# Batched product of two transposed fp32 matrices through bf16 matmuls

A Trainium2 kernel in Tile, and a series of changes to it. Each change is traced through the code, then its result is given.

For 16 batches of 512 × 512 operands the kernel computes `out = a.T @ b.T` with both inputs cast to bf16. SP loads each batch of `a` into one of four `a_sb` buffers and each pair of batches of `b` into one of three `b_sb` buffers; ACT casts `a` into `a_bf` and DVE casts `b` into `b_bf`. PE transposes `b_bf` into `bt_ps` as fp32 words that hold two bf16 values each, DVE copies them, one batch to each, into `bt_sb[0]` and `bt_sb[1]`, and PE multiplies into `o_ps[0]` and `o_ps[1]`. DVE and ACT copy those to `o_sb`, and ACT and SP store them. PE's `Fori` loop makes 8 trips of two batches and consumes its go semaphores by decrement in `take`, while SP, DVE and ACT wait on rising counts such as `b_in`, `a_in`, `turned` and `summed`.

## The reference

~~~python
import numpy as np
def setup_inputs():
    batch, m, k, n = 16, 512, 512, 512
    return {
        "a": np.random.randn(batch, k, m).astype(np.float32),
        "b": np.random.randn(batch, n, k).astype(np.float32),
    }
def reference(a: np.ndarray, b: np.ndarray) -> np.ndarray:
    return np.matmul(a.transpose(0, 2, 1), b.transpose(0, 2, 1)).astype(np.float32)
import numpy as _np_drawn
_drawn = setup_inputs
def setup_inputs():
    _np_drawn.random.seed(27415084)
    return _drawn()
~~~

## The kernel

This version passes the check below.

~~~python
from contextlib import ExitStack
import concourse.bass as bass
import concourse.tile as tile
from concourse import bass_utils, mybir
from concourse.masks import make_identity
from concourse._compat import with_exitstack
@with_exitstack
def kernel_body(
    ctx: ExitStack,
    tc: tile.TileContext,
    a: bass.AP,
    b: bass.AP,
    out: bass.AP,
):
    nc = tc.nc
    P = 128
    B, K, M = a.shape
    _, N, _ = b.shape
    KO = K // P
    KJ = KO // 2
    MO = M // P
    NR = 2 * N // P
    assert B % 2 == 0 and B > 8
    f32 = mybir.dt.float32
    cdt = mybir.dt.bfloat16
    a_v = a.rearrange("b (ki ko) m -> b ki ko m", ko=KO)
    b_v = b.rearrange("(p g) (ni r) k -> p (g ni) r k", g=2, r=NR)
    out_v = out.rearrange("b (mi mo) n -> b mi mo n", mo=MO)
    LOADS = 4
    PAIRS = 3
    OUTS = 5
    LAG = 3
    TAIL = 3
    H = B // 2
    STORED = H - (H - OUTS) + 1
    stored = tc.alloc_semaphore("stored")
    all_stored = nc.sync.alloc_register("all_stored")
    with tc.tile_critical():
        sb = lambda name, shape, dt: ctx.enter_context(nc.sbuf_tensor(name, shape, dt))
        ps = lambda name, shape, dt: ctx.enter_context(nc.psum_tensor(name, shape, dt))
        sem = tc.alloc_semaphore
        a_sb = [sb(f"a_sb{s}", [P, KO, M], f32) for s in range(LOADS)]
        b_sb = [sb(f"b_sb{s}", [P, NR, K], f32) for s in range(PAIRS)]
        o_sb = [sb(f"o_sb{s}", [P, 2, MO, N], f32) for s in range(OUTS)]
        a_bf = [sb(f"a_bf{s}", [P, KO, M], cdt) for s in range(2)]
        b_bf = sb("b_bf", [P, NR, K], cdt)
        bt_sb = [sb(f"bt_sb{s}", [P, KJ, N], f32) for s in range(2)]
        identity = sb("identity", [P, P], f32)
        bt_ps = ps("bt_ps", [P, KJ, NR, P], f32)
        o_ps = [ps(f"o_ps{s}", [P, MO // 2, N], f32) for s in range(2)]
        a_in = [sem(f"a_in{s}") for s in range(LOADS)]
        b_in = [sem(f"b_in{s}") for s in range(PAIRS)]
        o_out = [sem(f"o_out{s}") for s in range(OUTS)]
        turned = sem("turned")
        summed = sem("summed")
        last_go = sem("last_go")
        half_go = sem("half_go")
        id_go = sem("id_go")
        bc_go = sem("bc_go")
        bt_go = sem("bt_go")
        ac_go = sem("ac_go")
        od_go = sem("od_go")
        oa_go = sem("oa_go")
        def store(eng, j, part=slice(0, 2)):
            eng.dma_start(
                out_v[2 * j + part.start:2 * j + part.stop].rearrange("b p mo n -> p b mo n"),
                o_sb[j % OUTS][:, part],
            ).then_inc(o_out[j % OUTS] if j + OUTS < H else stored, 16)
        def run_sp(sp):
            for i in range(B):
                for p in ([0] if i == 0 else [(i + 1) // 2] if i % 2 and i + 1 < B else []):
                    if p >= PAIRS:
                        sp.wait_ge(turned, p - PAIRS + 1)
                    sp.dma_start(b_sb[p % PAIRS][:], b_v[p]).then_inc(b_in[p % PAIRS], 16)
                s, use = i % LOADS, i // LOADS
                if use:
                    sp.wait_ge(summed, MO * (i - LOADS) + 1)
                if i % 2 == 0 and i // 2 >= OUTS:
                    sp.wait_ge(o_out[i // 2 % OUTS], 16 * (i // 2 // OUTS))
                sp.dma_start(a_sb[s][:], a_v[i]).then_inc(a_in[s], 16)
            for j in range(H - TAIL, H - 1):
                sp.wait_ge(summed, MO * (2 * j + 2) + 3)
                store(sp, j)
            sp.wait_ge(summed, MO * (B - 1) + 1)
            sp.wait_ge(half_go, 1)
            store(sp, H - 1, slice(0, 1))
            sp.wait_ge(last_go, 3)
            store(sp, H - 1, slice(1, 2))
            sp.reg_mov(all_stored, 16 * STORED)
        def run_pool(pool):
            pool.sem_inc(od_go, 1)
            pool.sem_inc(oa_go, 1)
            pool.memset(identity[:], 0.0).then_inc(id_go, 1)
            pool.wait_ge(id_go, 1)
            pool.affine_select(
                out=identity[:],
                in_=identity[:],
                compare_op=mybir.AluOpType.not_equal,
                fill=1.0,
                base=0,
                pattern=[[-1, P]],
                channel_multiplier=1,
            ).then_inc(id_go, 1)
        def cast_a(act, i):
            s = i % LOADS
            act.wait_ge(a_in[s], 16 * (i // LOADS + 1))
            act.copy(a_bf[i % 2][:], a_sb[s][:]).then_inc(ac_go, 1)
        def copy_out(eng, i, rm, go):
            q = rm if isinstance(rm, int) else rm.stop - 1
            eng.wait_ge(summed, MO * i + q + 1)
            copy = eng.copy if eng is nc.scalar else eng.tensor_copy
            h = q // 2
            p = rm - 2 * h if isinstance(rm, int) else slice(None)
            copy(o_sb[i // 2 % OUTS][:, i % 2, rm, :], o_ps[h][:, p, :]).then_inc(go, 1)
        def run_dve(dve):
            def cast_b(p, h):
                n = 3 if h and p + 1 == H else 1
                r = slice(h * NR // 2, (h + 1) * NR // 2)
                dve.wait_ge(b_in[p % PAIRS], 16 * (p // PAIRS + 1))
                dve.tensor_copy(b_bf[:, r, :], b_sb[p % PAIRS][:, r, :]).then_inc(bc_go, n)
            def turn(p, g):
                if g == 0:
                    dve.wait_ge(turned, p + 1)
                dve.tensor_copy(
                    bt_sb[g][:].rearrange("p j (ni r) -> p j ni r", r=NR),
                    bt_ps[:].rearrange("p j r (g ni) -> p g j ni r", g=2)[:, g],
                ).then_inc(bt_go, 1)
            cast_b(0, 0)
            cast_b(0, 1)
            turn(0, 0)
            for p in range(H):
                if p + 1 < H:
                    cast_b(p + 1, 0)
                copy_out(dve, 2 * p, slice(0, 2), od_go)
                turn(p, 1)
                if p + 1 < H:
                    cast_b(p + 1, 1)
                    copy_out(dve, 2 * p + 1, slice(0, 2), od_go)
                    turn(p + 1, 0)
            copy_out(dve, B - 1, slice(0, 2), last_go)
        def run_act(act):
            cast_a(act, 0)
            for i in range(B - 1):
                cast_a(act, i + 1)
                copy_out(act, i, slice(2, 4), oa_go)
                j, odd = divmod(i - LAG, 2)
                if odd and 0 <= j < H - TAIL:
                    store(act, j)
            act.drain().then_inc(half_go, 1)
            copy_out(act, B - 1, 2, last_go)
            copy_out(act, B - 1, 3, last_go)
        def run_pe(pe):
            def take(s, n=1):
                pe.wait_ge(s, n).then_inc(s, -n)
            def turn(h):
                take(bc_go)
                w = b_bf[:].bitcast(f32).rearrange("p r (pk j) -> p r j pk", j=KJ)
                for j in range(KJ):
                    for r in range(h * NR // 2, (h + 1) * NR // 2):
                        last = pe.transpose(bt_ps[:, j, r, :], w[:, r, j, :], identity[:])
                if h:
                    last.then_inc(turned, 1)
            def half(x, h):
                a_r = a_bf[x][:].rearrange("p rk (pm rm) -> p rk rm pm", rm=MO)
                bt_h = bt_sb[x][:].bitcast(cdt).rearrange("p j (n h) -> p j h n", h=2)
                if h == 0:
                    if x == 0:
                        take(bt_go)
                    take(ac_go)
                take((od_go, oa_go)[h])
                for q in range(2):
                    for rk in range(KO):
                        last = pe.matmul(
                            o_ps[h][:, q, :],
                            a_r[:, rk, 2 * h + q, :],
                            bt_h[:, rk // 2, rk % 2, :],
                            start=(rk == 0),
                            stop=(rk == KO - 1),
                        )
                    last.then_inc(summed, 1)
            pe.wait_ge(id_go, 2)
            turn(0)
            turn(1)
            with pe.Fori(0, H) as _i:
                half(0, 0)
                half(0, 1)
                take(bt_go)
                turn(0)
                half(1, 0)
                turn(1)
                half(1, 1)
        run_sp(nc.sync)
        run_pool(nc.gpsimd)
        run_dve(nc.vector)
        run_act(nc.scalar)
        run_pe(nc.tensor)
    nc.sync.wait_ge(stored, nc.sync.snap(all_stored))
_INS = ['a', 'b']
_OUTS = [((16, 512, 512), 'float32')]
def kernel(**inputs):
    import numpy as _np
    import concourse.bacc as _bacc
    import concourse.tile as _tile
    from concourse import mybir as _mybir
    from concourse.bass_utils import run_bass_kernel_spmd as _run
    nc = _bacc.Bacc("TRN2", target_bir_lowering=False, num_devices=1)
    arrays, args = {}, []
    for name in _INS:
        a = _np.ascontiguousarray(inputs[name])
        if a.dtype.kind in "iu":
            a = a.astype(_np.int64)
        arrays[f"in_{name}_dram"] = a
        args.append(nc.dram_tensor(f"in_{name}_dram", a.shape, _mybir.dt.from_np(a.dtype), kind="ExternalInput").ap())
    for i, (shape, dtype) in enumerate(_OUTS):
        dt = _mybir.dt.from_np(_np.dtype(dtype))
        args.append(nc.dram_tensor(f"out_{i}_dram", shape, dt, kind="ExternalOutput").ap())
    with _tile.TileContext(nc) as tc:
        kernel_body(tc, *args)
    r = _run(nc, [arrays], core_ids=[0])
    got = tuple(r.results[0][f"out_{i}_dram"] for i in range(len(_OUTS)))
    return got[0]
~~~

## The check

Each version is built for the chip and then run in the instruction-level simulator with its race detector on. The run must end, and the outputs must be finite and agree with the reference within bounds. A version can fail by a data race (a PSUM bank conflict among them), a semaphore race, a deadlock, NaN or inf, wrong values, a read of memory that it has not written, or a refusal by the build. The simulator fills memory that was never written with NaN and refuses most reads of bytes that still belong to an earlier tile. Tile gives a tile its slot at its first write; tiles of one tag take their slots in the order in which the code first writes them, while other ready work may be reordered; a deadlock over slots is found when the kernel is built.

## Change 1, to the kernel above

~~~diff
--- before.py
+++ after.py
@@ -81,8 +81,7 @@
             for j in range(H - TAIL, H - 1):
                 sp.wait_ge(summed, MO * (2 * j + 2) + 3)
                 store(sp, j)
-            sp.wait_ge(summed, MO * (B - 1) + 1)
-            sp.wait_ge(half_go, 1)
+            sp.wait_ge(summed, MO * (B - 1) + 3)
             store(sp, H - 1, slice(0, 1))
             sp.wait_ge(last_go, 3)
             store(sp, H - 1, slice(1, 2))
~~~

Before storing the first half of the last pair, SP now waits for `summed` to reach `MO * (B - 1) + 3`, in place of the lower count together with `half_go`. Two things are to be checked: whether that count implies that both DVE's and ACT's copies of batch `B - 2` into `o_sb` have finished, and whether nothing still depends on a wait for `half_go`.

`summed` rises once per `q` of each `half`, four times a batch, and `MO * (B - 1) + 3` is 63. The 63rd increment belongs to the `q` = 0 group of `half(1, 1)` for batch 15. Ahead of that group PE has passed 16 takes of `od_go` and 16 of `oa_go`. Pool posts one count on each. DVE's `copy_out` posts 15 on `od_go` and ACT's `copy_out(act, i, slice(2, 4), oa_go)` posts 15 on `oa_go`, both for batches 0 to 14.

The sixteenth take of each therefore needs the copy of batch 14 to be finished. The Trainium skill, in "TensorE: Matmul & The Clock Gate", says matmuls complete in program order, so 63 stands behind both takes. Rows 0 to 3 of `o_sb[2][:, 0]` are complete when SP stores them.

The removed `sp.wait_ge(half_go, 1)` was the only wait for `half_go`. ACT's `act.drain().then_inc(half_go, 1)` still posts, and posting blocks nothing. Batch 15 stays guarded by `sp.wait_ge(last_go, 3)`, fed by one DVE and two ACT copies.

Verdict: it passes the check.

Result: the version passed the check.

## Change 2, to the kernel above

~~~diff
--- before.py
+++ after.py
@@ -25,6 +25,7 @@
     cdt = mybir.dt.bfloat16
     a_v = a.rearrange("b (ki ko) m -> b ki ko m", ko=KO)
     b_v = b.rearrange("(p g) (ni r) k -> p (g ni) r k", g=2, r=NR)
+    b0_v = b[0:2].rearrange("g (ni no) k -> g ni no k", no=NR // 2)
     out_v = out.rearrange("b (mi mo) n -> b mi mo n", mo=MO)
     LOADS = 4
     PAIRS = 3
@@ -35,7 +36,7 @@
     STORED = H - (H - OUTS) + 1
     stored = tc.alloc_semaphore("stored")
     all_stored = nc.sync.alloc_register("all_stored")
-    with tc.tile_critical():
+    with tc.tile_critical(sync_engine=nc.gpsimd.engine):
         sb = lambda name, shape, dt: ctx.enter_context(nc.sbuf_tensor(name, shape, dt))
         ps = lambda name, shape, dt: ctx.enter_context(nc.psum_tensor(name, shape, dt))
         sem = tc.alloc_semaphore
@@ -56,6 +57,8 @@
         last_go = sem("last_go")
         half_go = sem("half_go")
         id_go = sem("id_go")
+        b_first = sem("b_first")
+        turned_first = sem("turned_first")
         bc_go = sem("bc_go")
         bt_go = sem("bt_go")
         ac_go = sem("ac_go")
@@ -67,8 +70,12 @@
                 o_sb[j % OUTS][:, part],
             ).then_inc(o_out[j % OUTS] if j + OUTS < H else stored, 16)
         def run_sp(sp):
+            for g in range(2):
+                sp.dma_start(
+                    b_sb[0][:, g * NR // 2:(g + 1) * NR // 2, :], b0_v[g]
+                ).then_inc((b_first, b_in[0])[g], 16)
             for i in range(B):
-                for p in ([0] if i == 0 else [(i + 1) // 2] if i % 2 and i + 1 < B else []):
+                for p in [(i + 1) // 2] if i % 2 and i + 1 < B else []:
                     if p >= PAIRS:
                         sp.wait_ge(turned, p - PAIRS + 1)
                     sp.dma_start(b_sb[p % PAIRS][:], b_v[p]).then_inc(b_in[p % PAIRS], 16)
@@ -116,15 +123,25 @@
             def cast_b(p, h):
                 n = 3 if h and p + 1 == H else 1
                 r = slice(h * NR // 2, (h + 1) * NR // 2)
-                dve.wait_ge(b_in[p % PAIRS], 16 * (p // PAIRS + 1))
+                if p == 0 and h == 0:
+                    dve.wait_ge(b_first, 16)
+                else:
+                    dve.wait_ge(b_in[p % PAIRS], 16 * (p // PAIRS + 1))
                 dve.tensor_copy(b_bf[:, r, :], b_sb[p % PAIRS][:, r, :]).then_inc(bc_go, n)
             def turn(p, g):
                 if g == 0:
-                    dve.wait_ge(turned, p + 1)
-                dve.tensor_copy(
-                    bt_sb[g][:].rearrange("p j (ni r) -> p j ni r", r=NR),
-                    bt_ps[:].rearrange("p j r (g ni) -> p g j ni r", g=2)[:, g],
-                ).then_inc(bt_go, 1)
+                    dve.wait_ge(turned if p else turned_first, p + 1 if p else 1)
+                if p == 0:
+                    r = NR // 2
+                    bt = bt_ps[:, :, g * r:(g + 1) * r, :].rearrange("p j r ni -> p j ni r")
+                else:
+                    r = NR
+                    bt = bt_ps[:].rearrange("p j r (g ni) -> p g j ni r", g=2)[:, g]
+                for j in (slice(0, 1), slice(1, 2)) if p == g == 0 else (slice(0, KJ),):
+                    done = dve.tensor_copy(
+                        bt_sb[g][:, j].rearrange("p j (ni r) -> p j ni r", r=r), bt[:, j]
+                    )
+                done.then_inc(bt_go, 1)
             cast_b(0, 0)
             cast_b(0, 1)
             turn(0, 0)
@@ -152,14 +169,14 @@
         def run_pe(pe):
             def take(s, n=1):
                 pe.wait_ge(s, n).then_inc(s, -n)
-            def turn(h):
+            def turn(h, first=False):
                 take(bc_go)
                 w = b_bf[:].bitcast(f32).rearrange("p r (pk j) -> p r j pk", j=KJ)
                 for j in range(KJ):
                     for r in range(h * NR // 2, (h + 1) * NR // 2):
                         last = pe.transpose(bt_ps[:, j, r, :], w[:, r, j, :], identity[:])
-                if h:
-                    last.then_inc(turned, 1)
+                if h or first:
+                    last.then_inc(turned if h else turned_first, 1)
             def half(x, h):
                 a_r = a_bf[x][:].rearrange("p rk (pm rm) -> p rk rm pm", rm=MO)
                 bt_h = bt_sb[x][:].bitcast(cdt).rearrange("p j (n h) -> p j h n", h=2)
@@ -179,7 +196,7 @@
                         )
                     last.then_inc(summed, 1)
             pe.wait_ge(id_go, 2)
-            turn(0)
+            turn(0, first=True)
             turn(1)
             with pe.Fori(0, H) as _i:
                 half(0, 0)
~~~

The first pair is loaded batch by batch through `b0_v`, with `b_first`, `turned_first` and a separate copy path in `turn`, and the critical section names another sync engine. Two things are to be checked: whether `b0_v` and the pair-0 views in `turn` put each column in its place in `bt_sb`, and whether `turn(0, 0)` and `turn(0, 1)` read `bt_ps` only after the transposes they need.

`b0_v[g]` puts rows 4·`ni` to 4·`ni` + 3 of batch `g` on partition `ni`, in row slots 4`g` to 4`g` + 3 of `b_sb[0]`. The transpose of slot `r` puts them at `bt_ps[:, j, r, :]`, indexed by `ni`. For pair 0 `turn` reads slots `g * r:(g + 1) * r` with `r = NR // 2`, and writes `(ni r)`, column 4·`ni` + `r`. That is the loaded row order, so every column is in place.

`turn(0, 0)` waits for `turned_first`, posted by the last transpose of PE's first `turn(0)`, after both `j` of slots 0 to 3. Those slots fill banks 0 and 2 of `bt_ps`; the `turn(1)` that may run meanwhile writes banks 1 and 3. `turn(0, 1)` follows `copy_out(dve, 2 * p, slice(0, 2), od_go)`, which waits for `summed` at 2, reached in `half(0, 0)` behind `turn(1)`.

The Trainium skill, in "PSUM — Partial Sum Buffer", has matmuls complete in program order and VectorE's queue strict FIFO. Slots 4 to 7 are thus written, and `done` covers both `j` copies. In DVE's stream `cast_b(1, 0)` overwrites rows 0 to 3 of `b_bf` behind the wait for `turned_first`, and `cast_b(1, 1)` overwrites rows 4 to 7 behind `summed` at 2, so the transposes that read those rows are finished too.

Verdict: it passes the check.

Result: the version passed the check.

## Change 3, on top of change 1

~~~diff
--- before.py
+++ after.py
@@ -54,7 +54,6 @@
         turned = sem("turned")
         summed = sem("summed")
         last_go = sem("last_go")
-        half_go = sem("half_go")
         id_go = sem("id_go")
         bc_go = sem("bc_go")
         bt_go = sem("bt_go")
@@ -100,10 +99,11 @@
                 pattern=[[-1, P]],
                 channel_multiplier=1,
             ).then_inc(id_go, 1)
-        def cast_a(act, i):
+        def cast_a(eng, i, part, n):
             s = i % LOADS
-            act.wait_ge(a_in[s], 16 * (i // LOADS + 1))
-            act.copy(a_bf[i % 2][:], a_sb[s][:]).then_inc(ac_go, 1)
+            eng.wait_ge(a_in[s], 16 * (i // LOADS + 1))
+            copy = eng.copy if eng is nc.scalar else eng.tensor_copy
+            copy(a_bf[i % 2][:, part, :], a_sb[s][:, part, :]).then_inc(ac_go, n)
         def copy_out(eng, i, rm, go):
             q = rm if isinstance(rm, int) else rm.stop - 1
             eng.wait_ge(summed, MO * i + q + 1)
@@ -118,8 +118,7 @@
                 dve.wait_ge(b_in[p % PAIRS], 16 * (p // PAIRS + 1))
                 dve.tensor_copy(b_bf[:, r, :], b_sb[p % PAIRS][:, r, :]).then_inc(bc_go, n)
             def turn(p, g):
-                if g == 0:
-                    dve.wait_ge(turned, p + 1)
+                dve.wait_ge(turned, p + 1)
                 dve.tensor_copy(
                     bt_sb[g][:].rearrange("p j (ni r) -> p j ni r", r=NR),
                     bt_ps[:].rearrange("p j r (g ni) -> p g j ni r", g=2)[:, g],
@@ -128,24 +127,28 @@
             cast_b(0, 1)
             turn(0, 0)
             for p in range(H):
+                if p:
+                    dve.wait_ge(summed, MO * 2 * p)
+                turn(p, 1)
                 if p + 1 < H:
                     cast_b(p + 1, 0)
                 copy_out(dve, 2 * p, slice(0, 2), od_go)
-                turn(p, 1)
                 if p + 1 < H:
                     cast_b(p + 1, 1)
                     copy_out(dve, 2 * p + 1, slice(0, 2), od_go)
                     turn(p + 1, 0)
+            cast_a(dve, B - 1, slice(KO // 2, KO), 1)
             copy_out(dve, B - 1, slice(0, 2), last_go)
         def run_act(act):
-            cast_a(act, 0)
-            for i in range(B - 1):
-                cast_a(act, i + 1)
+            cast_a(act, 0, slice(None), 2)
+            for i in range(B - 2):
+                cast_a(act, i + 1, slice(None), 2)
                 copy_out(act, i, slice(2, 4), oa_go)
                 j, odd = divmod(i - LAG, 2)
                 if odd and 0 <= j < H - TAIL:
                     store(act, j)
-            act.drain().then_inc(half_go, 1)
+            cast_a(act, B - 1, slice(0, KO // 2), 1)
+            copy_out(act, B - 2, slice(2, 4), oa_go)
             copy_out(act, B - 1, 2, last_go)
             copy_out(act, B - 1, 3, last_go)
         def run_pe(pe):
@@ -165,7 +168,7 @@
                 if h == 0:
                     if x == 0:
                         take(bt_go)
-                    take(ac_go)
+                    take(ac_go, 2)
                 take((od_go, oa_go)[h])
                 for q in range(2):
                     for rk in range(KO):
@@ -179,15 +182,13 @@
                     last.then_inc(summed, 1)
             pe.wait_ge(id_go, 2)
             turn(0)
-            turn(1)
-            with pe.Fori(0, H) as _i:
+            with pe.Fori(0, B // 2) as _i:
                 half(0, 0)
+                turn(1)
                 half(0, 1)
-                take(bt_go)
+                half(1, 0)
+                half(1, 1)
                 turn(0)
-                half(1, 0)
-                turn(1)
-                half(1, 1)
         run_sp(nc.sync)
         run_pool(nc.gpsimd)
         run_dve(nc.vector)
~~~

The last batch's cast is split between ACT and DVE, `half_go` goes, and DVE's and PE's transpose steps are reordered, with PE's separate `take(bt_go)` removed. Two things are to be checked: whether DVE's `turn(p, 0)` can meet its wait on `turned` before PE's `half(0, 0)` needs `bt_go`, and whether `half(1, 0)` reads `bt_sb[1]` only after `turn(p, 1)` has filled it.

DVE's `turn` now begins with `dve.wait_ge(turned, p + 1)` for either `g`, and only PE's `turn(1)` posts `turned`, through `if h:`. PE runs `turn(0)` once, using one `bc_go`, and enters the loop at `half(0, 0)`. With `x == 0` that takes one `bt_go`, which only DVE's `turn` posts. DVE has cast both halves of pair 0 and stands in `turn(0, 0)`, waiting for `turned` at 1. `turn(1)` comes after `half(0, 0)` in the loop body. PE needs DVE's copy, DVE's copy needs PE's `turn(1)`, and both semaphores stay at 0: a deadlock in the first trip.

`half(1, 0)` takes no `bt_go`, but its `od_go` comes from the copy of batch `2 * p`, which DVE queues behind `turn(p, 1)`, so `bt_sb[1]` is filled in time. A second fault lies beside it. DVE posts two `bt_go` per pair and PE takes one per trip, so the next trip's `half(0, 0)` would pass on `turn(0, 1)`'s count and read pair 0's `bt_sb[0]`. The first trip never ends, so the deadlock is met first.

Verdict: it deadlocks.

Result: the version deadlocked.

~~~text
DeadlockException: Deadlock detected!
simulate(): machine quiescent with 13 timeline(s) still parked — deadlock:
  Core 0: PE waits for DVE, DVE waits for PE.
  The program has branches, so an instruction said to be still to come may never run.
  Core 0: PE is stuck at I-308 (EventSemaphore, just before kernel.py:175): bt_go (Sem118) is 0 and must be >= 1. DVE I-122 (TensorCopy, kernel.py:122) would add 1, but DVE is stuck at it; 15 more instructions would add to it.
  Core 0: DVE is stuck at I-122 (TensorCopy, kernel.py:122): turned (Sem113) is 0 and must be >= 1. PE I-327 (Matmult, kernel.py:162) would add 1, but comes 19 instructions after I-308, where PE is stuck.
  Core 0: PL is stuck at I-372 (Drain, just after kernel.py:93): SP_49 (Sem123) is 0 
~~~

## Change 4, to the kernel above

~~~diff
--- before.py
+++ after.py
@@ -71,7 +71,10 @@
                 for p in ([0] if i == 0 else [(i + 1) // 2] if i % 2 and i + 1 < B else []):
                     if p >= PAIRS:
                         sp.wait_ge(turned, p - PAIRS + 1)
-                    sp.dma_start(b_sb[p % PAIRS][:], b_v[p]).then_inc(b_in[p % PAIRS], 16)
+                    for r in (slice(0, NR // 2), slice(NR // 2, NR)) if p == 0 else (slice(0, NR),):
+                        sp.dma_start(
+                            b_sb[p % PAIRS][:, r, :], b_v[p][:, r, :]
+                        ).then_inc(b_in[p % PAIRS], 16)
                 s, use = i % LOADS, i // LOADS
                 if use:
                     sp.wait_ge(summed, MO * (i - LOADS) + 1)
@@ -116,7 +119,7 @@
             def cast_b(p, h):
                 n = 3 if h and p + 1 == H else 1
                 r = slice(h * NR // 2, (h + 1) * NR // 2)
-                dve.wait_ge(b_in[p % PAIRS], 16 * (p // PAIRS + 1))
+                dve.wait_ge(b_in[p % PAIRS], 16 * (p // PAIRS + 1 + (p % PAIRS == 0)))
                 dve.tensor_copy(b_bf[:, r, :], b_sb[p % PAIRS][:, r, :]).then_inc(bc_go, n)
             def turn(p, g):
                 if g == 0:
~~~

The first pair's load becomes two DMAs that each add 16 to `b_in[0]`, and `cast_b` waits for 16 more whenever `p % PAIRS == 0`. Two things are to be checked: whether the wait for pair 0 covers both DMAs into `b_sb[0]`, and whether the waits for every later pair match the totals that its own `b_in` semaphore reaches once that pair has landed.

SP loads pair 0 as `slice(0, NR // 2)` and `slice(NR // 2, NR)`, rows 0 to 3 and 4 to 7, each adding 16 to `b_in[0]`. For pair 0 the expression `16 * (p // PAIRS + 1 + (p % PAIRS == 0))` gives 32. The next load that adds to `b_in[0]` is pair 3, issued after `turned` has reached 1. PE posts that in `turn(1)`, after taking a `bc_go` from each cast of pair 0, and both casts have waited for 32. So 32 is reached only when both DMAs have landed, in whichever order they finish.

`b_in[0]` serves pairs 0, 3 and 6: its totals are 32, 48 and 64, and the waits are 32, 48 and 64. `b_in[1]` serves pairs 1, 4 and 7, where the added term is 0: totals and waits are 16, 32 and 48. `b_in[2]` serves pairs 2 and 5 with 16 and 32. Each wait equals the total with its own pair's load and, for pairs 1 to 7, lies 16 above the total without it. The next load of the same buffer waits for `turned` as pair 3's does, so no cast starts before its rows have landed.

Verdict: it passes the check.

Result: the version passed the check.

## Change 5, on top of change 4

~~~diff
--- before.py
+++ after.py
@@ -167,9 +167,8 @@
                 a_r = a_bf[x][:].rearrange("p rk (pm rm) -> p rk rm pm", rm=MO)
                 bt_h = bt_sb[x][:].bitcast(cdt).rearrange("p j (n h) -> p j h n", h=2)
                 if h == 0:
-                    if x == 0:
-                        take(bt_go)
-                    take(ac_go)
+                    take(bt_go)
+                    take(ac_go, 2)
                 take((od_go, oa_go)[h])
                 for q in range(2):
                     for rk in range(KO):
@@ -183,15 +182,13 @@
                     last.then_inc(summed, 1)
             pe.wait_ge(id_go, 2)
             turn(0)
-            turn(1)
-            with pe.Fori(0, H) as _i:
+            with pe.Fori(0, B // 2) as _i:
                 half(0, 0)
+                turn(1)
                 half(0, 1)
-                take(bt_go)
+                half(1, 0)
+                half(1, 1)
                 turn(0)
-                half(1, 0)
-                turn(1)
-                half(1, 1)
         run_sp(nc.sync)
         run_pool(nc.gpsimd)
         run_dve(nc.vector)
~~~

PE's loop is reordered so that `turn(1)` follows `half(0, 0)`, and each batch's first half takes one `bt_go` and two `ac_go`. Two things are to be checked: whether `cast_a` posts as many counts on `ac_go` as PE takes for each batch, and whether DVE can post the `bt_go` that `half(0, 0)` takes before PE has run `turn(1)`.

`cast_a` ends in `.then_inc(ac_go, 1)` and runs once per batch, 16 counts in all, while `take(ac_go, 2)` uses 32. ACT posts for batches 0 and 1 before its first `copy_out`, enough for `half(0, 0)`. For `half(1, 0)` only batch 2's cast adds a count before ACT waits for `summed` at 8 to copy batch 1 out, so PE would hold 1 of 2 there. That is a fault, but `take(bt_go)` stands ahead of it, already in `half(0, 0)`.

PE runs `turn(0)` once and enters the loop. `half(0, 0)` takes a `bt_go`, whose count is 0. Only DVE's `turn` posts it, and its first call, `turn(0, 0)`, waits under `if g == 0:` for `turned` at 1.

`turned` is posted by `last.then_inc(turned, 1)` under `if h:`, so by PE's `turn(1)`, which now follows `half(0, 0)`. PE waits for DVE's copy, and DVE waits for PE's `turn(1)`. Both counts stay at 0, `summed` never moves, and ACT waits for 4 behind them: a deadlock in the first trip.

Verdict: it deadlocks.

Result: the version deadlocked.

~~~text
DeadlockException: Deadlock detected!
simulate(): machine quiescent with 26 timeline(s) still parked — deadlock:
  core 0 I-124: parked on SemWait { wait: SyncWait { sync_type: semaphore, id: 113, ant_name: Some("turned"), wait_mode: sem_ge_imm, wait_value: Some(1), wait_reg: None }, receive_overhead_ns: 7 }
  core 0 I-126: parked on DeviceAcquire { device: Engine { engine: DVE, component: WAIT_STAGE }, role: OTHER, parts: DeviceParts { mask: 65535, mode: 0 } }
  core 0 I-128: parked on DeviceAcquire { device: Engine { engine: DVE, component: WAIT_STAGE }, role: OTHER, parts: DeviceParts { mask: 65535, mode: 0 } }
  core 0 I-129: parked on DeviceAcquire { device: Engine { engine: DVE, component: WAIT_STAGE }, role: OTHER, parts: DeviceParts { mask: 65535, mode: 0 } }
[cut]
~~~

## Change 6, on top of change 1

~~~diff
--- before.py
+++ after.py
@@ -54,7 +54,6 @@
         turned = sem("turned")
         summed = sem("summed")
         last_go = sem("last_go")
-        half_go = sem("half_go")
         id_go = sem("id_go")
         bc_go = sem("bc_go")
         bt_go = sem("bt_go")
@@ -100,10 +99,11 @@
                 pattern=[[-1, P]],
                 channel_multiplier=1,
             ).then_inc(id_go, 1)
-        def cast_a(act, i):
+        def cast_a(eng, i, part, n):
             s = i % LOADS
-            act.wait_ge(a_in[s], 16 * (i // LOADS + 1))
-            act.copy(a_bf[i % 2][:], a_sb[s][:]).then_inc(ac_go, 1)
+            eng.wait_ge(a_in[s], 16 * (i // LOADS + 1))
+            copy = eng.copy if eng is nc.scalar else eng.tensor_copy
+            copy(a_bf[i % 2][:, part, :], a_sb[s][:, part, :]).then_inc(ac_go, n)
         def copy_out(eng, i, rm, go):
             q = rm if isinstance(rm, int) else rm.stop - 1
             eng.wait_ge(summed, MO * i + q + 1)
@@ -118,8 +118,7 @@
                 dve.wait_ge(b_in[p % PAIRS], 16 * (p // PAIRS + 1))
                 dve.tensor_copy(b_bf[:, r, :], b_sb[p % PAIRS][:, r, :]).then_inc(bc_go, n)
             def turn(p, g):
-                if g == 0:
-                    dve.wait_ge(turned, p + 1)
+                dve.wait_ge(turned, p + 1)
                 dve.tensor_copy(
                     bt_sb[g][:].rearrange("p j (ni r) -> p j ni r", r=NR),
                     bt_ps[:].rearrange("p j r (g ni) -> p g j ni r", g=2)[:, g],
@@ -128,24 +127,28 @@
             cast_b(0, 1)
             turn(0, 0)
             for p in range(H):
+                if p:
+                    dve.wait_ge(summed, MO * 2 * p)
+                turn(p, 1)
                 if p + 1 < H:
                     cast_b(p + 1, 0)
                 copy_out(dve, 2 * p, slice(0, 2), od_go)
-                turn(p, 1)
                 if p + 1 < H:
                     cast_b(p + 1, 1)
                     copy_out(dve, 2 * p + 1, slice(0, 2), od_go)
                     turn(p + 1, 0)
+            cast_a(dve, B - 1, slice(KO // 2, KO), 1)
             copy_out(dve, B - 1, slice(0, 2), last_go)
         def run_act(act):
-            cast_a(act, 0)
-            for i in range(B - 1):
-                cast_a(act, i + 1)
+            cast_a(act, 0, slice(None), 2)
+            for i in range(B - 2):
+                cast_a(act, i + 1, slice(None), 2)
                 copy_out(act, i, slice(2, 4), oa_go)
                 j, odd = divmod(i - LAG, 2)
                 if odd and 0 <= j < H - TAIL:
                     store(act, j)
-            act.drain().then_inc(half_go, 1)
+            cast_a(act, B - 1, slice(0, KO // 2), 1)
+            copy_out(act, B - 2, slice(2, 4), oa_go)
             copy_out(act, B - 1, 2, last_go)
             copy_out(act, B - 1, 3, last_go)
         def run_pe(pe):
@@ -163,9 +166,8 @@
                 a_r = a_bf[x][:].rearrange("p rk (pm rm) -> p rk rm pm", rm=MO)
                 bt_h = bt_sb[x][:].bitcast(cdt).rearrange("p j (n h) -> p j h n", h=2)
                 if h == 0:
-                    if x == 0:
-                        take(bt_go)
-                    take(ac_go)
+                    take(bt_go)
+                    take(ac_go, 2)
                 take((od_go, oa_go)[h])
                 for q in range(2):
                     for rk in range(KO):
~~~

The last batch's cast is split between ACT and DVE, `half_go` goes, DVE's `turn(p, 1)` moves earlier, and each batch's first half takes one `bt_go` and two `ac_go`. Two things are to be checked: whether the casts post two counts on `ac_go` for every batch, and whether each `bt_go` that PE takes in its `Fori` body can be posted by `turn` before PE needs it.

ACT casts batches 0 to 14 with `n` = 2, which is 30 counts on `ac_go`. Batch 15 gets one from `cast_a(act, B - 1, slice(0, KO // 2), 1)` and one from DVE's `cast_a(dve, B - 1, slice(KO // 2, KO), 1)`. The 32 counts match 16 takes of 2, so this place holds.

PE's trip still contains its own `take(bt_go)`, and now both `half(0, 0)` and `half(1, 0)` take one: three per trip. DVE's `turn` posts two per pair, 16 against 24. In the first trip `half(0, 0)` uses the count of `turn(0, 0)` and the bare `take(bt_go)` that of `turn(0, 1)`. `half(1, 0)` then needs a third count, while `summed` stands at 4 from batch 0.

The third can come only from `turn(1, 0)`. DVE queues it behind `copy_out(dve, 2 * p + 1, slice(0, 2), od_go)`, which for batch 1 waits for `summed` at 4 + 1 + 1 = 6. Counts 5 and 6 are produced by the matmuls of `half(1, 0)`, where PE stands. PE waits for DVE and DVE for PE: a deadlock in the first trip.

Verdict: it deadlocks.

Result: the version deadlocked.

~~~text
DeadlockException: Deadlock detected!
simulate(): machine quiescent with 8 timeline(s) still parked — deadlock:
  Core 0: PE waits for DVE, DVE waits for PE.
  The program has branches, so an instruction said to be still to come may never run.
  Core 0: PE is stuck at I-347 (EventSemaphore, just before kernel.py:174): bt_go (Sem118) is 0 and must be >= 1. DVE I-134 (TensorCopy, kernel.py:122) would add 1, but comes 1 instruction after I-132, where DVE is stuck; 13 more instructions would add to it.
  Core 0: DVE is stuck at I-132 (TensorCopy, kernel.py:113): summed (Sem114) is 4 and must be >= 6. PE I-323 (Matmult, kernel.py:174) adds 1 on each pass of its loop, and PE is stuck in that loop at I-347; 7 more instructions would add to it.
[cut]
~~~
